# A change to a kernel

A Trainium2 kernel in raw Bass. Each change is traced through the code before it is run; then its result is given, and at the end why.

## The inputs

From the reference program:

~~~python
D_MODEL = 1024
BATCH = 1
SEQ = 256
DEPTH = 1
DEC_BATCH = 8
DEC_SEQ = 16
PAST_LEN = 128
CHUNK = 64
HEAD_DIM = 64
H_A = 8
H_B = 8
D_A = H_A * 2 * HEAD_DIM
D_B = H_B * HEAD_DIM
BAND_CHUNKS = 8
REL_CLIP = 128
Q_BLOCK = 128
SPLITS = [D_A, 2 * D_A, 3 * D_A, 3 * D_A + D_B, 3 * D_A + 2 * D_B, 3 * D_A + 3 * D_B,
          3 * D_A + 3 * D_B + D_MODEL]
N_IN = 3 * D_A + 3 * D_B + 2 * D_MODEL
N_EXPERTS = 64
TOP_K = 8
N_GROUP = 8
TOPK_GROUP = 4
D_EXPERT = 256
ROUTED_SCALE = 2.5
EXPERT_BLOCK = 256
ALPHA = (2 * DEPTH) ** 0.25
BETA = (8 * DEPTH) ** -0.25
LN_EPS = 1e-5
NEG = -1e30
kernel_name = "streaming_diffattn_chunkband_moe_step"
~~~

The reference program's inputs, by name, type and shape:

~~~text
x_prompt: float32 [1, 256, 1024]
x_sample: float32 [8, 16, 1024]
cache_k_diff: float32 [1, 8, 128, 8, 2, 64]
cache_v_diff: float32 [1, 8, 128, 8, 128]
cache_k_band: float32 [1, 8, 128, 8, 64]
cache_v_band: float32 [1, 8, 128, 8, 64]
c_prompt: float32 [1, 1024]
c_sample: float32 [8, 1024]
w_ada: float32 [1, 1024, 6144]
b_ada: float32 [1, 6144]
w_in: float32 [1, 1024, 6656]
b_in: float32 [1, 6656]
lambda_q1: float32 [1, 64]
lambda_k1: float32 [1, 64]
lambda_q2: float32 [1, 64]
lambda_k2: float32 [1, 64]
subln_g: float32 [1, 128]
rel_bias: float32 [1, 8, 257]
p_a: float32 [1, 1024, 1024]
p_b: float32 [1, 512, 1024]
w_out: float32 [1, 1024, 1024]
ln1_g: float32 [1, 1024]
ln1_b: float32 [1, 1024]
w_router: float32 [1, 1024, 64]
e_bias: float32 [1, 64]
w1: float32 [1, 64, 1024, 256]
w3: float32 [1, 64, 1024, 256]
w2: float32 [1, 64, 256, 1024]
ws1: float32 [1, 1024, 256]
ws3: float32 [1, 1024, 256]
ws2: float32 [1, 256, 1024]
ln2_g: float32 [1, 1024]
ln2_b: float32 [1, 1024]
~~~

## The kernel

This version passes the check below. Parts that the changes do not touch are left out, as marked.

~~~python
from contextlib import ExitStack
import concourse.bass as bass
import concourse.mybir as mybir
import numpy as np
ALU = mybir.AluOpType
ACT = mybir.ActivationFunctionType
AX = mybir.AxisListType
F32 = mybir.dt.float32
F16 = mybir.dt.float16
I32 = mybir.dt.int32
U32 = mybir.dt.uint32
F32R = mybir.dt.float32r
P = 128
D = 1024
KD = D // P
# ... lines 16 to 26 left out
CW = 512
E, TOPK, NG, TOPG, F = 64, 8, 8, 4, 256
SLOTS = 64
BASE = 32
PAIRS = E // 2
XB = E + (TOK * TOPK - E * (BASE + 1)) // SLOTS
# ... lines 33 to 38 left out
PW = 2
WB = 2 * PW
# ... lines 41 to 73 left out
def conditioning(nc, t, constants):
    PS = t.PS
    with ExitStack() as ctx:
# ... lines 77 to 133 left out
        def _(dve):
# ... lines 135 to 138 left out
            dve.tensor_copy(cT[:, :, 0:NC], PS[:, 0, 0:KD * NC].rearrange("p (k r) -> p k r", k=KD)).then_inc(ct_done, 1)
# ... lines 140 to 164 left out
        def _(pe):
            pe.wait_ge(t.ident_done, 2)
            pe.wait_ge(silu_done, 1)
            for k in range(KD):
                mm = pe.transpose(PS[:, 0, NC * k:NC * k + NC], c_rows[:, P * k:P * k + P], t.ident[0:NC, 0:NC])
            mm.then_inc(ct_mm, 1)
            pe.wait_ge(ct_done, 1)
            for i in range(2 * NA):
                c, h = i // 2, i % 2
                pe.wait_ge(ada_in[i], 16)
                for k in range(4):
                    for j in range(4):
                        mm = pe.matmul(PS[32 * j:32 * j + 32, c, 0:P], cT[:, 4 * h + k], ada[i][:, k, P * j:P * j + P],
                                       start=h + k == 0, stop=4 * h + k == KD - 1)
                mm.then_inc(ada_mm, 1)
            for n in range(6):
# ... lines 181 to 184 left out
                for k in range(4):
                    mm = pe.transpose(PS[:, 2 + n % 2, P * k:P * k + P], u[:, tile, P * (4 * half + k):P * (4 * half + k) + P], t.ident[:, :])
                mm.then_inc(ut_mm, 1)
def projection_in(nc, t, constants):
    PS = t.PS
    with ExitStack() as ctx:
# ... lines 191 to 278 left out
        def _(pe):
            def transpose_keys(c):
                for i in range(NT):
# ... lines 282 to 285 left out
                    for m in range(4):
                        mm = pe.transpose(PS[:, 6 + n % 2, P * m:P * m + P], keys[:, KEYS.index(c) % 2, i, P * m:P * m + P], t.ident[:, :])
                    mm.then_inc(kt_mm, 1)
            for c in range(NCH):
                for h in range(2):
                    g = 2 * c + h
                    pe.wait_ge(lo_done, g + 1)
                    for n in of_chunk[c]:
# ... lines 294 to 300 left out
                        for k in range(4):
                            K = 4 * h + k
                            for part, (u_part, w_part) in enumerate(((0, 0), (0, 1), (1, 0))):
                                w = w_lo[:, g % 2, k] if w_part else w_hi[:, g % 2, k]
                                start, stop = K + part == 0, K == KD - 1 and part == 2
# ... lines 306 to 319 left out
                if c < NA:
# ... lines 321 to 323 left out
                    for k in range(KD):
                        w = wada[0][:, k] if k < 6 else wada[1][:, k - 6]
                        for m in range(4):
                            mm = pe.matmul(PS[32 * m:32 * m + 32, 5, 0:P], t.cT[:, k], w[:, P * m:P * m + P], start=k == 0, stop=k == KD - 1)
# ... lines 328 to 366 left out
        def _(dve):
# ... lines 368 to 378 left out
            for c in range(NCH):
# ... lines 380 to 389 left out
                for n in of_chunk[c]:
                    i = jobs[n][1]
                    dve.wait_ge(z_mm, n + 1)
                    if c in GC:
# ... lines 394 to 398 left out
                        dve.sem_inc(z_ev_dve, 1)
# ... lines 400 to 404 left out
def attention_constants(t, sb, sb_early):
# ... lines 406 to 424 left out
    PS = t.PS
# ... lines 426 to 460 left out
    def vector_early(dve):
# ... lines 462 to 470 left out
        dve.tensor_copy(flip[:, :], t.ident[:, ::-1])
        dve.tensor_copy(flip16[:, :].rearrange("p (h q) -> p h q", q=NF),
                        t.ident[:, :].rearrange("p (h q) -> p h q", q=NF)[:, :, ::-1]).then_inc(flip_done, 1)
# ... lines 474 to 492 left out
        idv = t.ident[:, :].rearrange("p (i j q) -> p i j q", i=4, j=2)
# ... lines 494 to 515 left out
def attention_prompt(nc, t):
    PS = t.PS
    GR = [(tile, g) for tile in range(2) for g in range(6)]
    with ExitStack() as ctx:
# ... lines 520 to 549 left out
        def _(pe):
# ... lines 551 to 561 left out
            def turn(n):
                tile, g = GR[n]
                pe.wait_ge(a_done, n + 1)
                if n >= 1:
                    pe.wait_ge(at_ev, n)
                for m in range(nmat(tile, g)):
                    hd, st = m // (tile + 1), m % (tile + 1)
                    mm = pe.transpose(PS[:, 2 + m // 4, P * (m % 4):P * (m % 4) + P], A[:, n % 2, hd, P * st:P * st + P], t.ident[:, :])
                mm.then_inc(at_mm, 1)
# ... lines 571 to 586 left out
            def turn_out(tile):
                for n, b in enumerate((0, 1, 2) if tile == 0 else (2, 0, 1)):
# ... lines 589 to 596 left out
                    for m in range(4):
                        src = O[:, tile, P * (4 * b + m):P * (4 * b + m) + P] if b < 2 else OBt[:, tile, P * m:P * m + P]
                        mm = pe.transpose(PS[:, 5 + n * tile, P * m:P * m + P], src, t.ident[:, :])
                    mm.then_inc(ot_mm, 1)
            scores(0)
            for n in range(len(GR) + 2):
                if n + 1 < len(GR):
                    scores(n + 1)
                if 1 <= n <= len(GR):
                    turn(n - 1)
# ... lines 607 to 704 left out
def attention_sample(nc, t):
    PS = t.PS
    SW = PAST + NF
    with ExitStack() as ctx:
# ... lines 709 to 749 left out
        def _(pe):
            def turn_cache(b, groups=range(3)):
                pe.wait_ge(kcache_in[b % 2], 32 * (b // 2 + 1))
                for g in groups:
# ... lines 754 to 756 left out
                    for i in range(4):
                        mm = pe.transpose(PS[:, n % 2, P * i:P * i + P], kc[:, b % 2, 4 * g + i], t.ident[:, :])
# ... lines 759 to 772 left out
            def turn_p(b):
# ... lines 774 to 776 left out
                for m in range(6):
                    src = Ls[:, b % 2, m // 2, 0:PAST] if m % 2 == 0 else Pn[:, b % 2, m // 2]
                    mm = pe.transpose(PS[:, 3 + m // 4, P * (m % 4):P * (m % 4) + P], src, t.ident[:, :])
# ... lines 780 to 805 left out
            for n in range(2):
                for i in range(4):
                    mm = pe.transpose(PS[:, n, P * i:P * i + P], Os[:, 2, 4 * n + i], t.ident[:, :])
# ... lines 809 to 816 left out
            for n in range(2):
                for i in range(4):
                    mm = pe.transpose(PS[:, n, P * i:P * i + P], On[:, 4 * n + i], t.ident[:, :])
# ... lines 820 to 907 left out
def projection_out(nc, t):
    PS = t.PS
    with ExitStack() as ctx:
# ... lines 911 to 913 left out
        MT = sb("MT", [P, KD, TOK])
        U2 = sb("U2", [P, NT, D])
        Wa = sb("Wa", [P, 2, KD, CW])
# ... lines 917 to 936 left out
        def _(sp):
# ... lines 938 to 957 left out
            sp.dma_start(t.wr[:, :, :], t.w_router[0].rearrange("(p k) e -> p k e", k=KD)).then_inc(t.wr_in, 16)
            sp.dma_start(r.ebias[:, :], t.e_bias.to_broadcast([P, E])).then_inc(r.eb_in, 16)
            sp.dma_start(r.ws13[:, :, 0], t.ws1[0].rearrange("(p k) n -> p k n", k=KD)).then_inc(r.ws_in, 16)
            sp.dma_start(r.ws13[:, :, 1], t.ws3[0].rearrange("(p k) n -> p k n", k=KD)).then_inc(r.ws_in, 16)
# ... lines 962 to 973 left out
        def _(pe):
            def project(m):
# ... lines 976 to 980 left out
                for k in range(KD):
                    if k == 4:
                        pe.wait_ge(wa2_in[c], 16)
                    pe.matmul(PS[:, 2 * (m % 2)], t.oaT[:, k, q], Wa[:, c, k], start=k == 0, stop=k == KD - 1)
# ... lines 985 to 988 left out
            def turn(n):
                pe.wait_ge(m_ev, NT + 1 + n)
                for half in range(2):
                    j = 2 * n + half
                    if j >= 2:
                        pe.wait_ge(mt_ev, j - 1)
                    for k in range(4):
                        mm = pe.transpose(PS[:, 4 + j % 2, P * k:P * k + P], M[:, n, P * (4 * half + k):P * (4 * half + k) + P], t.ident[:, :])
                    mm.then_inc(mt_mm, 1)
            def out(n):
# ... lines 999 to 1003 left out
                for c in range(2):
                    pe.wait_ge(wa_in[c], 32)
                    pe.wait_ge(wa2_in[c], 32)
                    for k in range(KD):
                        mm = pe.matmul(PS[:, 2 * (n % 2) + c], MT[:, k, P * n:P * n + P], Wa[:, c, k], start=k == 0, stop=k == KD - 1)
                mm.then_inc(y_mm, 1)
            def turn_u2(n):
                pe.wait_ge(u2_done, n + 1)
                for half in range(2):
# ... lines 1013 to 1015 left out
                    for k in range(4):
                        mm = pe.transpose(PS[:, 4 + j % 2, P * k:P * k + P], U2[:, n, P * (4 * half + k):P * (4 * half + k) + P], t.ident[:, :])
                    mm.then_inc(u2t_mm, 1)
            for m in range(2 * NT):
                project(m)
                if m > NT:
                    turn(m - NT - 1)
            out(0)
            turn(2)
            for n in range(1, NT):
                out(n)
            def route(n):
                pe.wait_ge(u2t_ev, 2 * n + 2)
                for k in range(KD):
                    mm = pe.matmul(PS[:, 6, E * n:E * n + E], t.hT[:, k, P * n:P * n + P], wr[:, k], start=k == 0, stop=k == KD - 1)
# ... lines 1031 to 1067 left out
        def _(dve):
# ... lines 1069 to 1079 left out
            dve.tensor_scalar(r.half[:, :], r.tk[:, 0:1], float(SLOTS), None, ALU.is_ge)
            for h in range(2):
                dve.tensor_copy(r.io_m[:, SLOTS * h:SLOTS * h + SLOTS], r.io[:, 0:SLOTS])
            link(dve.tensor_scalar(r.tri[:, :], r.io[:, :], r.tk[:, 0:1], None, ALU.is_gt))
            for m, (c, n) in enumerate(jobs):
# ... lines 1085 to 1088 left out
                dve.sem_inc(m_ev, 1)
# ... lines 1090 to 1096 left out
            for n in range(NT):
# ... lines 1098 to 1102 left out
                dve.sem_inc(y_ev, 1)
# ... lines 1104 to 1111 left out
                dve.scalar_tensor_tensor(U2[:, n].rearrange("r (k p) -> r p k", k=KD), m.rearrange("r (p k) -> r p k", k=KD),
                                         lns[1].rstd[:, 0:1], shift2[:, n // 2].rearrange("r (p k) -> r p k", k=KD),
                                         ALU.mult, ALU.add).then_inc(u2_done, 1)
SHARED_B = (7, 4, 5)
def shared_up(pe, t, n):
    for k in range(KD):
        mm = pe.matmul(t.PS[:, SHARED_B[n]], t.hT[:, k, P * n:P * n + P], t.router.ws13[:, k].rearrange("p j n -> p (j n)"),
                       start=k == 0, stop=k == KD - 1)
    mm.then_inc(t.router.s_mm, 1)
def router_state(sb):
    r = Shared()
    r.ws13, r.ebias = sb("ws13", [P, KD, 2, F]), sb("ebias", [P, E])
# ... lines 1124 to 1137 left out
def expert_at(turn, slot):
    return turn + E // WB * slot
def load_up(sp, t, e, i):
    sp.dma_start(t.W13[:, i, 0], of_expert(t.w1v, e)).then_inc(t.wup_in[i], 16)
    sp.dma_start(t.W13[:, i, 1], of_expert(t.w3v, e)).then_inc(t.wup_in[i], 16)
def load_down(sp, t, e, i):
    sp.dma_start(t.W2[:, i], of_expert(t.w2v, e)).then_inc(t.wdown_in[i], 16)
def routing(nc, t):
    PS = t.PS
    with ExitStack() as ctx:
# ... lines 1148 to 1168 left out
        sh_g, sh_h, sh_T = sb("sh_g", [P, 2, F]), sb("sh_h", [P, NT, F]), sb("sh_T", [P, 2, 2, P])
# ... lines 1170 to 1182 left out
        def _(pe):
# ... lines 1184 to 1189 left out
            def shared_down(n):
# ... lines 1191 to 1193 left out
                for j in range(2):
                    mm = pe.transpose(PS[:, 6, P * j:P * j + P], sh_h[:, n, P * j:P * j + P], t.ident[:, :])
# ... lines 1196 to 1222 left out
        def _(act):
            for n in range(NT):
# ... lines 1225 to 1227 left out
                act.activation(sh_g[:, n % 2], PS[:, SHARED_B[n], 0:F], ACT.Silu).then_inc(s_silu, 1)
# ... lines 1229 to 1238 left out
        def _(dve):
            link = make_link(dve, dve_step)
            dve.wait_ge(r.eb_in, 16)
            def hidden(n):
                dve.wait_ge(s_silu, n + 1)
                dve.tensor_tensor(sh_h[:, n].rearrange("r (j p) -> r p j", j=2), sh_g[:, n % 2].rearrange("r (p j) -> r p j", j=2),
                                  PS[:, SHARED_B[n], F:2 * F].rearrange("r (p j) -> r p j", j=2), ALU.mult).then_inc(s_hid, 1)
            def choose(first, last):
                tiles, count = slice(first, last), last - first
# ... lines 1248 to 1250 left out
                for n in range(first, last):
# ... lines 1252 to 1270 left out
                for n in range(first, last):
                    ins = dve.max(t8[:, n], bi[:, n])
                link(ins)
                for n in range(first, last):
# ... lines 1275 to 1277 left out
                for n in range(first, last):
# ... lines 1279 to 1281 left out
                for n in range(first, last):
# ... lines 1283 to 1301 left out
            for m in range(1, (TOK - BASE + SLOTS - 1) // SLOTS):
                link(dve.scalar_tensor_tensor(ext[:, :], cnt[:, :], float(BASE + SLOTS * m), ext[:, :], ALU.is_gt, ALU.add))
            link(dve.tensor_tensor_scan(inc[:, :], r.one_e[:, :], ext[:, :], 0.0, ALU.mult, ALU.add))
            link(dve.tensor_tensor(base[:, :], inc[:, :], ext[:, :], ALU.subtract))
            link(dve.tensor_scalar(base[:, :], base[:, :], float(SLOTS), float(PAIRS * SLOTS - BASE), ALU.mult, ALU.add))
# ... lines 1307 to 1319 left out
            dve.tensor_scalar(flat(si), flat(rows), SLOTS - 1, None, ALU.bitwise_and)
            link(dve.tensor_scalar(flat(ci), flat(rows), 6, None, ALU.logical_shift_right))
            dve.tensor_copy(flat(sf), flat(si))
            link(dve.tensor_copy(flat(cf), flat(ci)))
            for n in range(NT):
                if n >= 2:
                    dve.wait_ge(list_mm, n - 1)
                dve.tensor_tensor(SL[:, n % 2], r.io_m[:, :].unsqueeze(1).to_broadcast([P, TOPK, P]),
                                  sf[:, n].unsqueeze(2).to_broadcast([P, TOPK, P]), ALU.is_equal)
                for k in range(TOPK):
                    ins = dve.tensor_scalar(CB[:, n % 2, k], io[:, 0:NBLK], cf[:, n, k:k + 1], r.at[:, n, k:k + 1], ALU.is_equal, ALU.mult)
                ins.then_inc(code_done, 1)
            dve.memset(t.ov[:, 0:1], 0)
            dve.tensor_copy(t.ov[:, 1:E + 1], inc[0:1, :])
            dve.memset(t.tokens[:, NBLK:NBLK + 2], 2 ** 16)
            dve.wait_ge(list_mm, NT)
            listed = PS[:, 5, 0:NBLK]
            link(dve.tensor_scalar(none[:, :], listed, 0.5, float(2 ** 16), ALU.is_lt, ALU.mult))
            link(dve.scalar_tensor_tensor(place[:, :], listed, -1.0, none[:, :], ALU.add, ALU.add))
            link(dve.tensor_copy(dest[:, :], place[:, :]))
            dve.tensor_scalar(t.tokens[:, 0:NBLK], dest[0:SLOTS, :], 3, None, ALU.logical_shift_right)
            dve.tensor_scalar(t.dest[:, :], place[:, :], 2.0, r.half[:, 0:1], ALU.mult, ALU.add)
            weights()
def experts(nc, t):
    PS = t.PS
    XT_B, UP_B, HT_B, Y_B, XH_B, XY_B = 0, 1, 4, 5, 6, 7
    with ExitStack() as ctx:
        sb = lambda n, s, d=F32: ctx.enter_context(nc.sbuf_tensor(n, s, d))
        sem = t.phase_semaphore
        XG = t.hT[:, :, :].rearrange("p k q -> p (k q)")[0:SLOTS, 0:2 * D].rearrange("p (i d) -> p i d", i=2)
        XGo = t.hT[:, :, :].rearrange("p k q -> p (k q)")[0:SLOTS, 2 * D:3 * D]
        XT, XTo = sb("XT", [P, PW, KD, SLOTS]), sb("XTo", [P, KD, SLOTS])
        sg, hid, hidT = sb("sg", [SLOTS, PW, F]), sb("hid", [SLOTS, PW, F]), sb("hidT", [P, PW, 2, SLOTS])
        sgo, hido, hidTo = sb("sgo", [SLOTS, F]), sb("hido", [SLOTS, F]), sb("hidTo", [P, 2, SLOTS])
        outputs = t.obT[:, :, :].rearrange("p u q -> p (u q)").rearrange("p (i n) -> p i n", n=CW)
        Y, Yo = outputs[:, 0:PW], outputs[:, PW]
        ix, ixo = sb("ix", [SLOTS, PW], I32), sb("ixo", [SLOTS, 1], I32)
        dx, dxo = sb("dx", [P, PW], I32), sb("dxo", [P, 1], I32)
        g_in = [sem(f"g_in{i}") for i in range(PW)]
        y_out = [sem(f"y_out{i}") for i in range(PW)]
        ix_done, dx_done, xt_mm, xt_ev, h_mm, silu_done, hid_done, ht_mm, ht_ev, yy_mm, yy_ev = (sem(x) for x in
            ("ix_done", "dx_done", "xt_mm", "xt_ev", "h_mm", "esilu_done", "hid_done", "ht_mm", "ht_ev", "yy_mm", "yy_ev"))
        o_ix, o_dx, o_in, o_xt, o_xe, o_h, o_silu, o_hid, o_ht, o_he, o_y, o_ye, o_out = (sem(x) for x in
            ("o_ix", "o_dx", "o_in", "o_xt", "o_xe", "o_h", "o_silu", "o_hid", "o_ht", "o_he", "o_y", "o_ye", "o_out"))
        waited = sem("waited")
        G = [t.W13[:, 2 * n:2 * n + 2].rearrange("p e h k f -> p (e h k f)").rearrange("p (k d) -> p k d", k=TOPK) for n in range(2)]
        G.append(t.W2[:, :, :, :].rearrange("p e j d -> p (e j d)").rearrange("p (k d) -> p k d", k=TOPK))
        SUM_B = (1, 4, 6)
        OWN = (2, 2, 3)
        diag, vec = [sb(f"diag{n}", [P, TOPK - OWN[n], P]) for n in range(NT)], sb("vec", [P, 4, D])
        vec_in = sem("vec7_in")
        lns = [layer_norm_state(t, sb, sem, f"_7{n}") for n in range(NT)]
        row_in = [[sem(f"row_in{n}_{k}") for k in range(TOPK)] for n in range(NT)]
        diag_done, scaled0, row_pe, y_done, fin_out = (sem(x) for x in
            ("diag_done", "scaled0", "row_pe", "y_done", "fin_out"))
        dve_step = sem("comb_dve")
        block = ctx.enter_context(nc.Block())
        def extra_bounds(eng, n):
            return [eng.value_load(t.ov[0:1, bass.ds(n * 2 + c, 1)], min_val=0, max_val=XB) for c in range(3)]
        def extra(eng, lo, hi, step):
            with eng.If(lo < hi):
                with eng.Fori(lo, hi) as g:
                    step(g)
        def once_above(eng, semaphore, count):
            if not isinstance(count, int) or count > 0:
                eng.wait_ge(semaphore, count)
        def stand_alone(eng):
            eng.sem_inc(waited, 1)
        LOOPS = (PAIRS - 3) // PW
        def loops(eng, body):
            for n in range(PW):
                body(n, n, 0, n)
            with eng.Fori(1, LOOPS) as it:
                for i in range(PW):
                    body(it * PW + i, i, it, None)
            for n in range(LOOPS * PW, PAIRS):
                body(n, n % PW, n // PW, n)
        def within(n, ahead):
            return n is None or n + ahead < PAIRS
        @block.sync
        def _(sp):
# ... lines 1401 to 1414 stand in the diff
            sp.dma_start(vec[:, 3], t.ln2_b.to_broadcast([P, D])).then_inc(vec_in, 16)
            loops(sp, body)
            total = sp.value_load(t.ov[0:1, E:E + 1], min_val=0, max_val=XB)
            for i in range(PW):
                sp.wait_ge(y_out[i], 16 * PAIRS // PW)
            sp.wait_ge(o_out, total * 16 + 16)
            stand_alone(sp)
            rows = t.y_dram.rearrange("(t k h) d -> t k (h d)", k=TOPK, h=2)
            for n in range(NT):
                for k in (0, 3, 1, 4, 2, 5, 6, 7) if OWN[n] == 3 else (2, 0, 3, 1, 4, 5, 6, 7):
                    sp.dma_start(G[n][:, k], rows[P * n:P * n + P, k]).then_inc(row_in[n][k], 16)
            for n in range(2):
                sp.wait_ge(y_done, n + 1)
                sp.dma_start(t.yp[P * n:P * n + P], t.acc[:, n]).then_inc(fin_out, 16)
            for h in range(2):
                sp.wait_ge(y_done, NT + h)
                sp.dma_start(t.ys[:, CW * h:CW * h + CW], t.acc[:, 2, CW * h:CW * h + CW]).then_inc(fin_out, 16)
            sp.wait_ge(fin_out, 64)
        @block.gpsimd
        def _(pool):
            def fetch(dst, places, done):
                pool.indirect_dma_start(dst, None, t.h_dram, bass.IndirectOffsetOnAxis(ap=places, axis=0),
                                        bounds_check=TOK - 1, oob_is_err=False).then_inc(done, 16)
            def gather(n, i, count):
                pool.tensor_copy(ix[:, i:i + 1], t.tokens[:, bass.ds(n, 1)]).then_inc(ix_done, 1)
                pool.wait_ge(ix_done, count)
                stand_alone(pool)
                fetch(XG[:, i], ix[:, i:i + 1], g_in[i])
            def gather_extra(g, count):
                pool.tensor_copy(ixo[:, 0:1], t.tokens[:, bass.ds(g + PAIRS, 1)]).then_inc(o_ix, 1)
                pool.wait_ge(o_ix, count)
                stand_alone(pool)
                fetch(XGo, ixo[:, 0:1], o_in)
            def step(g):
                pool.wait_ge(o_xt, g + 2)
                gather_extra(g + 2, g + 1)
                pool.wait_ge(o_ye, g + 2)
                pool.tensor_copy(dxo[:, 0:1], t.dest[:, bass.ds(g + PAIRS, 1)]).then_inc(o_dx, 1)
                pool.wait_ge(o_dx, g + 1)
                stand_alone(pool)
                pool.indirect_dma_start(t.y_dram, bass.IndirectOffsetOnAxis(ap=dxo[:, 0:1], axis=0), Yo[:, :], None,
                                        bounds_check=TOK * TOPK * 2 - 1, oob_is_err=False).then_inc(o_out, 16)
            def body(n, i, it, fixed):
                first = extra_bounds(pool, n)
                if within(fixed, 3):
                    pool.wait_ge(xt_mm, n + 2)
                    gather(n + 3, (i + 1) % 2, n + 1)
                for c in range(2):
                    extra(pool, first[c], first[c + 1], step)
                once_above(pool, y_out[i], it * 16)
                pool.tensor_copy(dx[:, i:i + 1], t.dest[:, bass.ds(n, 1)]).then_inc(dx_done, 1)
                pool.wait_ge(dx_done, n + 1)
                pool.wait_ge(yy_ev, n + 1)
                stand_alone(pool)
                pool.indirect_dma_start(t.y_dram, bass.IndirectOffsetOnAxis(ap=dx[:, i:i + 1], axis=0), Y[:, i], None,
                                        bounds_check=TOK * TOPK * 2 - 1, oob_is_err=False).then_inc(y_out[i], 16)
            fetch(XG[:, 0], t.tokens[:, 0:1], g_in[0])
            fetch(XGo, t.tokens[:, PAIRS:PAIRS + 1], o_in)
            fetch(XG[:, 1], t.tokens[:, 1:2], g_in[1])
            pool.dma_start(Yo[:, 0:128], t.h_dram[0:P, 0:128]).then_inc(o_out, 16)
            pool.wait_ge(xt_mm, 1)
            fetch(XG[:, 0], t.tokens[:, 2:3], g_in[0])
            pool.wait_ge(o_xt, 1)
            fetch(XGo, t.tokens[:, PAIRS + 1:PAIRS + 2], o_in)
            loops(pool, body)
            total = pool.value_load(t.ov[0:1, E:E + 1], min_val=0, max_val=XB)
            pool.wait_ge(o_in, total * 16 + 32)
            stand_alone(pool)
            for n in range(NT):
                rsqrts(pool, lns[n], 0)
        @block.tensor
        def _(pe):
            def turn(n, i, it):
                pe.wait_ge(g_in[i], (it + 1) * 16)
                once_above(pe, xt_ev, n)
                stand_alone(pe)
                for k in range(KD):
                    mm = pe.transpose(PS[:, XT_B, SLOTS * k:SLOTS * k + SLOTS], XG[:, i, P * k:P * k + P], t.ident[0:SLOTS, 0:SLOTS])
                mm.then_inc(xt_mm, 1)
            def up(n, i, it):
                for c in range(2):
                    pe.wait_ge(t.wup_in[2 * i + c], (it + 1) * 32)
                pe.wait_ge(xt_ev, n + 1)
                stand_alone(pe)
                for k in range(KD):
                    for h in range(2):
                        for c in range(2):
                            mm = pe.matmul(PS[64 * h + 32 * c:64 * h + 32 * c + 32, UP_B + i, 0:F], XT[:, i, k, 32 * c:32 * c + 32],
                                           t.W13[:, 2 * i + c, h, k], start=k == 0, stop=k == KD - 1)
                mm.then_inc(h_mm, 1)
            def turn_extra():
# ... lines 1506 to 1553 stand in the diff
                        for c in range(2):
# ... lines 1555 to 1561 stand in the diff
            loops(pe, body)
            pe.wait_ge(diag_done, 1)
            for n in range(NT):
                for k in range(OWN[n], TOPK):
                    pe.wait_ge(row_in[n][k], 16)
                    for c in range(2):
                        mm = pe.matmul(PS[:, SUM_B[n] + c], diag[n][:, k - OWN[n]], G[n][:, k, CW * c:CW * c + CW],
                                       start=k == OWN[n], stop=k == TOPK - 1)
                mm.then_inc(row_pe, 1)
        @block.scalar
        def _(act):
            def evict(n, i):
                act.wait_ge(xt_mm, n + 1)
                once_above(act, h_mm, n - PW + 1)
                act.copy(XT[:, i].rearrange("p k s -> p (k s)"), PS[:, XT_B]).then_inc(xt_ev, 1)
            def silu(n, i):
                act.wait_ge(h_mm, n + 1)
                once_above(act, hid_done, n - PW + 1)
                act.activation(sg[:, i], PS[0:SLOTS, UP_B + i, 0:F], ACT.Silu).then_inc(silu_done, 1)
            def turned_extra(count):
                act.wait_ge(o_xt, count)
                act.copy(XTo[:, :, :].rearrange("p k s -> p (k s)"), PS[:, 3]).then_inc(o_xe, 1)
            def step(g):
                act.wait_ge(o_h, g + 2)
                act.activation(sgo[:, :], PS[0:SLOTS, XH_B, 0:F], ACT.Silu).then_inc(o_silu, 1)
                turned_extra(g + 2)
            def body(n, i, it, fixed):
                first = extra_bounds(act, n)
                silu(n, i)
                if within(fixed, 1):
                    evict(n + 1, (i + 1) % PW)
                for c in range(2):
                    extra(act, first[c], first[c + 1], step)
            evict(0, 0)
            turned_extra(1)
            loops(act, body)
            for n in range(NT):
                act.wait_ge(row_in[n][0], 16)
                act.mul(G[n][:, 0], G[n][:, 0], t.wts[:, n, 0:1]).then_inc(scaled0, 1)
        @block.vector
        def _(dve):
            def hidden(n, i):
                dve.wait_ge(silu_done, n + 1)
# ... lines 1605 to 1630 stand in the diff
            for n in range(NT):
                for k in range(OWN[n], TOPK):
                    ins = dve.tensor_scalar(diag[n][:, k - OWN[n]], t.ident[:, :], t.wts[:, n, k:k + 1], None, ALU.mult)
            ins.then_inc(diag_done, 1)
            for n in range(NT):
                a = t.acc[:, n]
                link(dve.tensor_tensor(a, a, vec[:, n // 2], ALU.mult))
                link(dve.scalar_tensor_tensor(a, t.X[:, n], ALPHA, a, ALU.mult, ALU.add))
            loops(dve, body)
            def moments(n):
                ln, x = lns[n], t.acc[:, n]
                for h in range(2):
                    link(dve.bn_stats(ln.stats[:, 6 * h:6 * h + 6], x[:, CW * h:CW * h + CW]))
                link(dve.bn_aggr(ln.mv[:, :], ln.stats[:, :]))
                dve.tensor_scalar(ln.mv[:, 1:2], ln.mv[:, 1:2], EPS, None, ALU.add).then_inc(ln.var_done, 1)
            for n in range(NT):
                a, r, gate = t.acc[:, n], G[n][:, 0], vec[:, n // 2]
                summed = PS[:, SUM_B[n]:SUM_B[n] + 2].rearrange("p b x -> p (b x)")
                dve.wait_ge(scaled0, n + 1)
                for k in range(1, OWN[n]):
                    dve.wait_ge(row_in[n][k], 16)
                    link(dve.scalar_tensor_tensor(r, G[n][:, k], t.wts[:, n, k:k + 1], r, ALU.mult, ALU.add))
                if n < NT - 1:
                    dve.wait_ge(row_pe, n + 1)
                    link(dve.tensor_tensor(r, r, summed, ALU.add))
                    link(dve.tensor_tensor(r, r, gate, ALU.mult))
                    link(dve.tensor_tensor(a, a, r, ALU.add))
                else:
                    link(dve.tensor_tensor(r, r, gate, ALU.mult))
                    link(dve.tensor_tensor(a, a, r, ALU.add))
                    dve.wait_ge(row_pe, n + 1)
                    link(dve.tensor_tensor(r, summed, gate, ALU.mult))
                    link(dve.tensor_tensor(a, a, r, ALU.add))
                moments(n)
                link(dve.scalar_tensor_tensor(a, a, lns[n].mv[:, 0:1], vec[:, 2], ALU.subtract, ALU.mult))
                dve.wait_ge(lns[n].rstd_done, 1)
                parts = [slice(0, D)] if n < NT - 1 else [slice(CW * h, CW * h + CW) for h in range(2)]
                for cols in parts:
                    dve.scalar_tensor_tensor(a[:, cols], a[:, cols], lns[n].rstd[:, 0:1], vec[:, 3, cols], ALU.mult, ALU.add).then_inc(y_done, 1)
INS = ["x_prompt", "x_sample", "cache_k_diff", "cache_v_diff", "cache_k_band", "cache_v_band", "c_prompt",
       "c_sample", "w_ada", "b_ada", "w_in", "b_in", "lambda_q1", "lambda_k1", "lambda_q2", "lambda_k2",
       "subln_g", "rel_bias", "p_a", "p_b", "w_out", "ln1_g", "ln1_b", "w_router", "e_bias", "w1", "w3", "w2",
       "ws1", "ws3", "ws2", "ln2_g", "ln2_b"]
OUTS = [("y_prompt", (1, SEQ, D)), ("y_sample", (NSEQ, NF, D)),
        ("k_diff_prompt", (1, 1, SEQ, HA, 2, HD)), ("v_diff_prompt", (1, 1, SEQ, HA, 2 * HD)),
        ("k_band_prompt", (1, 1, SEQ, HB, HD)), ("v_band_prompt", (1, 1, SEQ, HB, HD)),
        ("k_diff_sample", (1, NSEQ, NF, HA, 2, HD)), ("v_diff_sample", (1, NSEQ, NF, HA, 2 * HD)),
        ("k_band_sample", (1, NSEQ, NF, HB, HD)), ("v_band_sample", (1, NSEQ, NF, HB, HD))]
class Shared:
    pass
def streaming_layer(nc, a, o):
    t = Shared()
    t.x_prompt, t.x_sample, t.c_prompt, t.c_sample = a["x_prompt"], a["x_sample"], a["c_prompt"], a["c_sample"]
    t.w_ada, t.b_ada, t.w_in, t.b_in = a["w_ada"], a["b_ada"], a["w_in"], a["b_in"]
    t.subln_g, t.rel_bias, t.p_a, t.p_b = a["subln_g"], a["rel_bias"], a["p_a"], a["p_b"]
    t.w_out, t.ln1_g, t.ln1_b, t.w_router = a["w_out"], a["ln1_g"], a["ln1_b"], a["w_router"]
    t.e_bias, t.ws1, t.ws3, t.ws2 = a["e_bias"], a["ws1"], a["ws3"], a["ws2"]
    t.ln2_g, t.ln2_b = a["ln2_g"], a["ln2_b"]
    t.lq1, t.lk1, t.lq2, t.lk2 = (a[n] for n in ("lambda_q1", "lambda_k1", "lambda_q2", "lambda_k2"))
    t.ckd = a["cache_k_diff"].rearrange("l b s h j d -> (l b) s h (j d)")
    t.cvd = a["cache_v_diff"].rearrange("l b s h d -> (l b) s h d")
    t.ckb = a["cache_k_band"].rearrange("l b s (u j) d -> (l b) s u (j d)", j=2)
    t.cvb = a["cache_v_band"].rearrange("l b s (u j) d -> (l b) s u (j d)", j=2)
    t.w1v = a["w1"].rearrange("l e (p k) n -> (l e) p k n", k=KD)
    t.w3v = a["w3"].rearrange("l e (p k) n -> (l e) p k n", k=KD)
    t.w2v = a["w2"].rearrange("l e (p k) n -> (l e) p k n", k=2)
    t.yp = o["y_prompt"].rearrange("b s d -> (b s) d")
    t.ys = o["y_sample"].rearrange("b s d -> (b s) d")
    t.kdp = o["k_diff_prompt"].rearrange("l b s h j d -> (l b s) (h j d)")
    t.kds = o["k_diff_sample"].rearrange("l b s h j d -> (l b s) (h j d)")
    t.vdp = o["v_diff_prompt"].rearrange("l b s h d -> (l b s) (h d)")
    t.vds = o["v_diff_sample"].rearrange("l b s h d -> (l b s) (h d)")
    t.kbp = o["k_band_prompt"].rearrange("l b s h d -> (l b s) (h d)")
    t.kbs = o["k_band_sample"].rearrange("l b s h d -> (l b s) (h d)")
    t.vbp = o["v_band_prompt"].rearrange("l b s h d -> (l b s) (h d)")
    t.vbs = o["v_band_sample"].rearrange("l b s h d -> (l b s) (h d)")
    t.mod = nc.dram_tensor("mod", (1 + NSEQ, 6 * D), F32, kind="Internal").ap()
    t.rev_dram = nc.dram_tensor("rev_table", (HB, 3 * CLIP), F32, kind="Internal").ap()
    t.gates = nc.dram_tensor("gates", (len(GC), TOK, CW), F32, kind="Internal").ap()
    t.h_dram = nc.dram_tensor("h_rows", (TOK, D), F32, kind="Internal").ap()
    t.y_dram = nc.dram_tensor("expert_rows", (TOK * TOPK * 2, CW), F32, kind="Internal").ap()
    with ExitStack() as ctx:
        t.PS = ctx.enter_context(nc.psum_tensor("PS", [P, 8, CW], F32))
        used = []
        def scoped(scope, name, shape, dtype=F32):
            used.append(name)
            return scope.enter_context(nc.sbuf_tensor(f"{name}_{len(used)}", shape, dtype))
        t.power = scoped(ctx, "power", [P, 2 * NSEQ])
        t.ident = scoped(ctx, "ident", [P, P])
        t.X = scoped(ctx, "X", [P, NT, D])
        t.wr = scoped(ctx, "wr", [P, KD, E])
        t.hT = scoped(ctx, "hT", [P, KD, TOK])
        t.ident_done = ctx.enter_context(nc.semaphore("ident_done"))
        t.wup_in = [ctx.enter_context(nc.semaphore(f"wup_in{i}")) for i in range(WB)]
        t.wdown_in = [ctx.enter_context(nc.semaphore(f"wdown_in{i}")) for i in range(WB)]
        t.phase_sems = []
        def phase_semaphore(name):
            t.phase_sems.append(nc.alloc_semaphore(name=name))
# ... lines 1729 to 1734 left out
        def build_identity(pool):
            pool.memset(t.power[:, :], -0.5)
            pool.memset(t.ident[:, :], 0.0).then_inc(t.ident_done, 1)
            pool.wait_ge(t.ident_done, 1)
            pool.affine_select(out=t.ident[:, :], in_=t.ident[:, :], compare_op=ALU.not_equal, fill=1.0, base=0,
# ... lines 1740 to 1754 left out
        if True:
            with ExitStack() as attention:
# ... lines 1757 to 1765 left out
                with ExitStack() as scope:
                    t.raw = scoped(scope, "raw", [P, 2, 4, CW])
                    t.u_hi = scoped(scope, "u_hi", [P, KD, TOK], F32R)
                    t.u_lo = scoped(scope, "u_lo", [P, NT, KD, P], F32R)
                    t.cT = scoped(scope, "cT", [P, KD, 32])
# ... lines 1771 to 1787 left out
        t.tokens = scoped(ctx, "tokens", [SLOTS, NBLK + 2], I32)
        t.dest = scoped(ctx, "dest", [P, NBLK], I32)
        t.ov = scoped(ctx, "ov", [1, E + 1], I32)
        with ExitStack() as scope:
            t.W13 = scoped(scope, "W13", [P, WB, 2, KD, F])
            t.W2 = scoped(scope, "W2", [P, WB, 2, D])
# ... lines 1794 to 1809 left out
~~~

## The check

Each version is built for the chip and then run in the instruction-level simulator with its race detector on. The run must end, and the outputs must be finite and agree with the reference within bounds. A version can fail by a data race, a semaphore race, a deadlock, NaN or inf, wrong values, a read of memory that it has not written, or a refusal by the build. The simulator fills memory that was never written with NaN and refuses most reads of bytes that still belong to an earlier tile.

## Change 1, to the kernel above

~~~diff
--- before.py
+++ after.py
@@ -1401,14 +1401,17 @@
             def body(n, i, it, fixed):
                 if within(fixed, PW):
                     sp.wait_ge(h_mm, n + 1)
+                    before = []
                     for c in range(2):
                         used = sp.value_load(t.ov[0:1, bass.ds(n * 2 + (c + 1), 1)], min_val=0, max_val=XB)
+                        before.append(used)
                         sp.wait_ge(o_h, used + 1)
                         stand_alone(sp)
                         load_up(sp, t, expert_at(it + 1, 2 * i + c), 2 * i + c)
                     sp.wait_ge(yy_mm, n + 1)
-                    stand_alone(sp)
                     for c in range(2):
+                        sp.wait_ge(o_y, before[c] + 1)
+                        stand_alone(sp)
                         load_down(sp, t, expert_at(it + 1, 2 * i + c), 2 * i + c)
             t.load_mod(sp, vec, 5, vec_in)
             sp.dma_start(vec[:, 2], t.ln2_g.to_broadcast([P, D])).then_inc(vec_in, 16)
@@ -1506,48 +1509,51 @@
                 for k in range(KD):
                     mm = pe.transpose(PS[:, 3, SLOTS * k:SLOTS * k + SLOTS], XGo[:, P * k:P * k + P], t.ident[0:SLOTS, 0:SLOTS])
                 mm.then_inc(o_xt, 1)
+            def extra_up(slot, g):
+                pe.wait_ge(o_xe, g + 1)
+                stand_alone(pe)
+                for k in range(KD):
+                    for h in range(2):
+                        mm = pe.matmul(PS[64 * h:64 * h + 64, XH_B, 0:F], XTo[:, k], t.W13[:, slot, h, k], start=k == 0, stop=k == KD - 1)
+                mm.then_inc(o_h, 1)
+            def extra_turn(g):
+                pe.wait_ge(o_in, (g + 2) * 16)
+                stand_alone(pe)
+                turn_extra()
+            def extra_hid(g):
+                pe.wait_ge(o_hid, g + 1)
+                stand_alone(pe)
+                for j in range(2):
+                    mm = pe.transpose(PS[:, HT_B, P + SLOTS * j:P + SLOTS * j + SLOTS], hido[:, P * j:P * j + P], t.ident[0:SLOTS, 0:SLOTS])
+                mm.then_inc(o_ht, 1)
+            def extra_down(slot, it, g):
+                pe.wait_ge(t.wdown_in[slot], (it + 1) * 16)
+                pe.wait_ge(o_he, g + 1)
+                pe.wait_ge(o_ye, g + 1)
+                stand_alone(pe)
+                for j in range(2):
+                    for h in range(2):
+                        mm = pe.matmul(PS[64 * h:64 * h + 64, XY_B], hidTo[:, j], t.W2[:, slot, j, CW * h:CW * h + CW], start=j == 0, stop=j == 1)
+                mm.then_inc(o_y, 1)
             def extra_block(slot, it):
                 def step(g):
-                    pe.wait_ge(o_xe, g + 1)
-                    stand_alone(pe)
-                    for k in range(KD):
-                        for h in range(2):
-                            mm = pe.matmul(PS[64 * h:64 * h + 64, XH_B, 0:F], XTo[:, k], t.W13[:, slot, h, k], start=k == 0, stop=k == KD - 1)
-                    mm.then_inc(o_h, 1)
-                    pe.wait_ge(o_in, (g + 2) * 16)
-                    stand_alone(pe)
-                    turn_extra()
-                    pe.wait_ge(o_hid, g + 1)
-                    stand_alone(pe)
-                    for j in range(2):
-                        mm = pe.transpose(PS[:, HT_B, SLOTS * j:SLOTS * j + SLOTS], hido[:, P * j:P * j + P], t.ident[0:SLOTS, 0:SLOTS])
-                    mm.then_inc(o_ht, 1)
-                    pe.wait_ge(t.wdown_in[slot], (it + 1) * 16)
-                    pe.wait_ge(o_he, g + 1)
-                    pe.wait_ge(o_ye, g + 1)
-                    stand_alone(pe)
-                    for j in range(2):
-                        for h in range(2):
-                            mm = pe.matmul(PS[64 * h:64 * h + 64, XY_B], hidTo[:, j], t.W2[:, slot, j, CW * h:CW * h + CW], start=j == 0, stop=j == 1)
-                    mm.then_inc(o_y, 1)
+                    extra_up(slot, g)
+                    extra_turn(g)
+                    extra_hid(g)
+                    extra_down(slot, it, g)
                 return step
-            def body(n, i, it, fixed):
-                up(n, i, it)
-                if within(fixed, 1):
-                    turn(n + 1, (i + 1) % PW, it + (i + 1) // PW)
-                first = extra_bounds(pe, n)
-                for c in range(2):
-                    extra(pe, first[c], first[c + 1], extra_block(2 * i + c, it))
-                for c in range(2):
-                    pe.wait_ge(t.wdown_in[2 * i + c], (it + 1) * 16)
-                once_above(pe, yy_ev, n)
+            def turn_hid(n, i):
+                pe.wait_ge(hid_done, n + 1)
                 once_above(pe, ht_ev, n)
-                pe.wait_ge(hid_done, n + 1)
                 stand_alone(pe)
                 for j in range(2):
                     mm = pe.transpose(PS[:, HT_B, SLOTS * j:SLOTS * j + SLOTS], hid[:, i, P * j:P * j + P], t.ident[0:SLOTS, 0:SLOTS])
                 mm.then_inc(ht_mm, 1)
+            def down(n, i, it):
+                for c in range(2):
+                    pe.wait_ge(t.wdown_in[2 * i + c], (it + 1) * 16)
                 pe.wait_ge(ht_ev, n + 1)
+                once_above(pe, yy_ev, n)
                 stand_alone(pe)
                 for j in range(2):
                     for h in range(2):
@@ -1555,7 +1561,31 @@
                             mm = pe.matmul(PS[64 * h + 32 * c:64 * h + 32 * c + 32, Y_B], hidT[:, i, j, 32 * c:32 * c + 32],
                                            t.W2[:, 2 * i + c, j, CW * h:CW * h + CW], start=j == 0, stop=j == 1)
                 mm.then_inc(yy_mm, 1)
+            def body(n, i, it, fixed):
+                first = extra_bounds(pe, n)
+                up(n, i, it)
+                if within(fixed, 1):
+                    turn(n + 1, (i + 1) % PW, it + (i + 1) // PW)
+                def lead(slot, g):
+                    extra_up(slot, g)
+                    turn_hid(n, i)
+                    extra_turn(g)
+                    extra_hid(g)
+                    down(n, i, it)
+                    extra_down(slot, it, g)
+                with pe.If(first[0] < first[2]):
+                    with pe.If(first[0] < first[1]):
+                        lead(2 * i, first[0])
+                        extra(pe, first[0] + 1, first[1], extra_block(2 * i, it))
+                        extra(pe, first[1], first[2], extra_block(2 * i + 1, it))
+                    with pe.If(first[0] >= first[1]):
+                        lead(2 * i + 1, first[1])
+                        extra(pe, first[1] + 1, first[2], extra_block(2 * i + 1, it))
+                with pe.If(first[0] >= first[2]):
+                    turn_hid(n, i)
+                    down(n, i, it)
             pe.sem_inc(o_h, 1)
+            pe.sem_inc(o_y, 1)
             turn(0, 0, 0)
             pe.wait_ge(o_in, 16)
             turn_extra()
@@ -1605,26 +1635,44 @@
                 once_above(dve, ht_mm, n - PW + 1)
                 dve.tensor_tensor(hid[:, i].rearrange("r (j p) -> r p j", j=2), sg[:, i].rearrange("r (p j) -> r p j", j=2),
                                   PS[SLOTS:P, UP_B + i, 0:F].rearrange("r (p j) -> r p j", j=2), ALU.mult).then_inc(hid_done, 1)
-            def step(g):
+            def product(g):
                 dve.wait_ge(o_silu, g + 1)
                 dve.tensor_tensor(hido[:, :].rearrange("r (j p) -> r p j", j=2), sgo[:, :].rearrange("r (p j) -> r p j", j=2),
                                   PS[SLOTS:P, XH_B, 0:F].rearrange("r (p j) -> r p j", j=2), ALU.mult).then_inc(o_hid, 1)
+            def turned_product(g):
                 dve.wait_ge(o_ht, g + 1)
-                dve.tensor_copy(hidTo[:, :, :].rearrange("p j s -> p (j s)"), PS[:, HT_B, 0:P]).then_inc(o_he, 1)
+                dve.tensor_copy(hidTo[:, :, :].rearrange("p j s -> p (j s)"), PS[:, HT_B, P:2 * P]).then_inc(o_he, 1)
+            def extra_rows(g):
                 dve.wait_ge(o_out, g * 16 + 16)
-                dve.wait_ge(o_y, g + 1)
+                dve.wait_ge(o_y, g + 2)
                 dve.tensor_copy(Yo[:, :], PS[:, XY_B]).then_inc(o_ye, 1)
+            def step(g):
+                product(g)
+                turned_product(g)
+                extra_rows(g)
+            def turned_hid(n, i):
+                dve.wait_ge(ht_mm, n + 1)
+                once_above(dve, yy_mm, n - PW + 1)
+                dve.tensor_copy(hidT[:, i].rearrange("p j s -> p (j s)"), PS[:, HT_B, 0:P]).then_inc(ht_ev, 1)
+            def rows_of(n, i, it):
+                dve.wait_ge(yy_mm, n + 1)
+                once_above(dve, y_out[i], it * 16)
+                dve.tensor_copy(Y[:, i], PS[:, Y_B]).then_inc(yy_ev, 1)
             def body(n, i, it, fixed):
                 first = extra_bounds(dve, n)
                 hidden(n, i)
-                for c in range(2):
-                    extra(dve, first[c], first[c + 1], step)
-                dve.wait_ge(ht_mm, n + 1)
-                once_above(dve, yy_mm, n - PW + 1)
-                dve.tensor_copy(hidT[:, i].rearrange("p j s -> p (j s)"), PS[:, HT_B, 0:P]).then_inc(ht_ev, 1)
-                dve.wait_ge(yy_mm, n + 1)
-                once_above(dve, y_out[i], it * 16)
-                dve.tensor_copy(Y[:, i], PS[:, Y_B]).then_inc(yy_ev, 1)
+                def lead(g):
+                    turned_hid(n, i)
+                    product(g)
+                    turned_product(g)
+                    rows_of(n, i, it)
+                    extra_rows(g)
+                with dve.If(first[0] < first[2]):
+                    lead(first[0])
+                    extra(dve, first[0] + 1, first[2], step)
+                with dve.If(first[0] >= first[2]):
+                    turned_hid(n, i)
+                    rows_of(n, i, it)
             dve.sem_inc(o_ye, 1)
             link = make_link(dve, dve_step)
             dve.wait_ge(vec_in, 64)
~~~

### Trace

1. The diff in order.
- SP body: keeps both `used` registers in `before`. Each `load_down` now also waits `o_y >= before[c] + 1`.
- PE: the extra step is split into `extra_up` (bank 6, `o_h`), `extra_turn` (bank 3, `o_xt`), `extra_hid` (bank 4, now columns 128 to 255, `o_ht`) and `extra_down` (bank 7, `o_y`).
- PE: `turn_hid` (bank 4, columns 0 to 127) and `down` (bank 5) become functions. The body uses nested `If`, with `lead` for the first extra block. `o_y` gets an initial 1.
- DVE: `step` is split. It reads bank 4 columns P:2P, and `extra_rows` waits `o_y >= g + 2`. A DVE `lead` interleaves the pieces.

2. Counts of `o_y`. `pe.sem_inc(o_y, 1)` gives 1, and `extra_down(g)` brings it to g+2. DVE waits g+2: for g=0 that is 2, for g=5 it is 7. SP after slot c needs all extras below `first[c+1]` finished, which is `o_y = first[c+1] + 1`, exactly `before[c] + 1`. With no extras so far it is 1, met by the initial increment. The other `o_y` waits in print are none, so the offset is applied everywhere.

3. Does SP overwrite W2 too early, now that `yy_mm` fires before `extra_down`? For slot 2i, extras `first[0]..first[1]-1` read `t.W2[:, slot]`; SP waits on their last `o_y` and on `yy_mm n+1` for the ordinary `down`. The `wdown_in` wait of `extra_down` precedes its `o_y` increment, so the next increment of `wdown_in` follows every wait at the old count. Without extras, `down` and `yy_mm` do both. For W13, `h_mm n+1` and `o_h used+1` are unchanged.

4. Do the PE and DVE branches take the same g sequence? Take bounds (3,5,6). PE: lead(2i,3), extra 4..4, then extra 5..5 in slot 2i+1. DVE: lead(3), extra 4..5. Bounds (3,3,5): PE's second inner branch gives lead(2i+1,3), then 4; DVE lead(3), then 4. Bounds (3,3,3): both take the last `If`. Bounds (3,4,4): lead(3), and both remaining `extra` calls are empty by `eng.If(lo < hi)`. The registers are not changed by the bodies, so exactly one branch of each complementary pair runs.

5. Deadlock walk, first body with an extra, n=0, bounds (0,1,1).
- PE `up(0)` gives `h_mm`=1 and `turn(1)` gives `xt_mm`=2. `extra_up(0)` needs `o_xe`>=1, from ACT's `turned_extra(1)`; `o_h` becomes 2.
- ACT does silu(0), evict(1), then step(0), whose `o_h`>=2 is met, giving `o_silu`=1.
- DVE `hidden(0)` gives `hid_done`=1. PE `turn_hid` gives `ht_mm`=1. DVE `turned_hid` gives `ht_ev`=1, then `product(0)` gives `o_hid`=1.
- PE `extra_turn(0)` needs `o_in`>=32, supplied by the two initial `XGo` fetches. `extra_hid` gives `o_ht`=1, and `down` needs `ht_ev`>=1.
- DVE `turned_product` gives `o_he`=1; `rows_of` meets `yy_mm`=1. PE `extra_down` needs `o_ye`>=1 (the initial one), giving `o_y`=2. DVE `extra_rows` needs `o_out`>=16, from the preliminary Pool DMA.

6. Could Pool block on its own scatter? Its `step(g)` runs before the ordinary scatter of n and needs `o_ye g+2`, which now follows `rows_of(n)`. That needs `y_out[i] >= it*16`, only the scatter of body n-2, already issued by Pool. `extra_rows(g)` needs Pool's step(g-1). `xt_mm n+2` comes from `turn(n+1)`, ahead of the extras. At n=31, `within(fixed, 1)` skips the turn on PE and the evict on ACT alike, and Pool skips its gather. The order holds for a middle trip too, for instance n=10, it=5, where `y_out[0]`>=80 covers n=0,2,4,6,8.

7. Bank 4 now holds two regions, and disjoint columns still collide in one bank and quadrant. Can PE write one while DVE reads the other?
- `turn_hid(n)` after earlier extras: PE waited `o_he g+1` in each `extra_down`, so `turned_product` reads are done. Earlier `turned_hid` is covered by `once_above(pe, ht_ev, n)`.
- `extra_hid(g)` in `lead`, after DVE `turned_hid(n)`: PE waits `o_hid g+1`, raised by `product(g)`, which follows `turned_hid` on DVE. PE has not yet waited on `ht_ev n+1` here. The VectorE queue is strict FIFO as the Trainium skill's PSUM page states, and its VectorE page says the next operation does not normally start until the pipe empties. The exception it describes concerns the visibility of written data; here the older instruction's PSUM read must end before the younger completes. `product` also reads a full F=256 columns after the older copy's 128. Its completion increment therefore comes after that read.
- The second extra, g+1: `o_he g+1` was waited before it. No overlap remains.

8. Other PSUM banks. Bank 5: `down(n)` waits `yy_ev n`. Bank 7: `extra_down(g)` waits `o_ye g+1`, which is after `extra_rows(g-1)`. Bank 6: `extra_up(g)` follows `extra_hid(g-1)`, which waited `o_hid g`, after both readers. Bank 3: `extra_turn(g)` rewrites it after `o_xe g+1`. Banks 1 and 2: `up(n)` follows `turn_hid(n-2)` with its `hid_done` wait; ACT's read is behind `silu_done`.

9. SBUF buffers.
- `hido`: `product(g)` follows DVE's `o_ht g` wait in `turned_product(g-1)`.
- `hidTo`: `turned_product(g)` follows the `o_y g+1` wait in `extra_rows(g-1)`.
- `sgo`: ACT's step(g) waits `o_h g+2`, after PE's `o_hid g` wait.
- `hidT[:, i]`: `yy_mm n-1` guards the read of body n-2. `hid[:, i]`: `ht_mm n-1`.
- `Yo`: `o_out` wait retained. `Y[:, i]`: `y_out` wait retained.

10. Does the final stage still find banks 4 to 7 and W13/W2 free? SP loads G only after both `y_out` totals (256 each) and `o_out` total. Those scatters follow `yy_ev` and `o_ye`, hence all DVE reads and all PE weight reads. PE's sums wait `row_in`.

11. Build legality. Columns P:2P stay in the 512-column bank. `hidTo` gets 128 columns from 128. Read columns 128 to 255 are exactly those `extra_hid` writes (two slices of 64). New constructs are `>=` on registers, `first[0] + 1` as a `Fori` start and nested `If`. `sp.wait_ge(o_h, used + 1)` already shows register sums. Moving `extra_bounds(pe, n)` ahead of `up` adds no load and `t.ov` is filled in routing. Whether values computed in one branch are reused outside it, and how many registers stay live, is not visible; no printed line shows a refusal.

12. Weighing: every new count matches and the chain in step 5 closes. The riskiest access is `extra_hid` writing bank 4 beside the `turned_hid` read, closed by `pe.wait_ge(o_hid, g + 1)` with DVE queue order. Next is the W2 reload, closed by `sp.wait_ge(o_y, before[c] + 1)`. The remaining risk is the builder's handling of the added control flow. The forecast is a pass.

Verdict before the run: it passes the check (chance of passing: 80 in 100).

### Result

The version passed the check. It also gave the right result on a Trainium2 chip.

## Why change 1 passed

A near version failed with a data race:

~~~text
RaceCondition: Single-core race (core 0)
WRITE(W2_64) without proper synchronization with prior op READ(W2_64) which is PE instruction #2541, but this WRITE is only synchronized with PE instructions through #2540. The current op is SDMA packets on HWDGE queue of SP (qSPDynamicHW) engines 0,1,2,3,4,5,6,7,8,9,10,11,12,13,14,15 (#214 on engine 0).
Prior Instruction I-6746 :  PE Matmult out=[dt.float32@PS_set+3584:[[4096, 64], [1, 512]]] in=[dt.float32@W2_64_set+2048:[[8192, 128], [1, 512]], dt.float32@hidTo_set:[[128, 128], [1, 64]]] start_tensor_calc=True stop_tensor_calc=False tile_size=(128, 64) tile_position=(0, 0) 
[cut]
~~~

From that version to this one:

~~~diff
--- before.py
+++ after.py
@@ -1402,12 +1402,15 @@
                 if within(fixed, PW):
                     sp.wait_ge(h_mm, n + 1)
+                    before = []
                     for c in range(2):
                         used = sp.value_load(t.ov[0:1, bass.ds(n * 2 + (c + 1), 1)], min_val=0, max_val=XB)
+                        before.append(used)
                         sp.wait_ge(o_h, used + 1)
                         stand_alone(sp)
                         load_up(sp, t, expert_at(it + 1, 2 * i + c), 2 * i + c)
                     sp.wait_ge(yy_mm, n + 1)
-                    stand_alone(sp)
                     for c in range(2):
+                        sp.wait_ge(o_y, before[c] + 1)
+                        stand_alone(sp)
                         load_down(sp, t, expert_at(it + 1, 2 * i + c), 2 * i + c)
             t.load_mod(sp, vec, 5, vec_in)
@@ -1583,4 +1586,5 @@
                     down(n, i, it)
             pe.sem_inc(o_h, 1)
+            pe.sem_inc(o_y, 1)
             turn(0, 0, 0)
             pe.wait_ge(o_in, 16)
@@ -1641,5 +1645,5 @@
             def extra_rows(g):
                 dve.wait_ge(o_out, g * 16 + 16)
-                dve.wait_ge(o_y, g + 1)
+                dve.wait_ge(o_y, g + 2)
                 dve.tensor_copy(Yo[:, :], PS[:, XY_B]).then_inc(o_ye, 1)
             def step(g):
~~~

The change moves `down(n, i, it)` ahead of `extra_down(slot, it, g)` in `lead`. `yy_mm` therefore rises before the extra block has read its `t.W2[:, slot]`. In the kernel before the change every extra block ran first on PE, so `sp.wait_ge(yy_mm, n + 1)` covered those reads too.

The near version still relied on `yy_mm` alone. Its message blames an SP queue WRITE of `W2_64` against a PE matmul. Output offset 3584 is 7 × 512, bank 7 (`XY_B`); the other operand is `hidTo`. Offset 2048 in W2 is slot 1, with `j` = 0 and `h` = 0. This is the first matmul of an `extra_down` on slot 1, PE #2541. The write is ordered only through #2540, likely the last matmul of the `down` before it.

The passing version adds `sp.wait_ge(o_y, before[c] + 1)` before each `load_down`. With `pe.sem_inc(o_y, 1)`, `o_y` reaches g + 2 after block g, so the wait covers all blocks below `first[c + 1]`, and is met at 1 with none. DVE's wait moves to `g + 2` to match.

The rule comes from the code and the message: a reload must wait on an increment that shows the last matmul reading the slot complete, such as the one on that matmul itself.

The trace in hindsight. The forecast was right. Step 3 decided it, with the counts of step 2: `o_y` is g + 2 after block g, and SP waits `first[c+1] + 1`. One wording in step 7 is false: "The exception it describes concerns the visibility of written data". The VectorE page also says that a next operation that is not held starts earlier. The conclusion stands by that page's model: `turned_hid` reads PSUM from partition 0 and `product` from `SLOTS` = 64, another quadrant, so `product` is held until the copy has finished. The other counts recheck, among them 80 for five scatters and 256 per `y_out`. Step 11 left register reuse and builder handling of nested `If` open; the result settles that the build accepts them here.

To carry over. When a matmul that signals "weights free" is moved ahead of other readers of the same weight slot, check that the reload also waits for the last of those readers, and that any offset added to that semaphore is carried into every wait on it.
